# A change to a kernel

A Trainium2 kernel in raw Bass. Each change is traced through the code before it is run; then its result is given, and at the end why.

## The inputs

From the reference program:

~~~python
D_MODEL = 1024
BATCH = 1
SEQ = 256
DEPTH = 1
CHUNK = 64
EPS = 1e-6
GLA_HEADS = 4
GLA_DK = D_MODEL // 2
GLA_DV = D_MODEL
GLA_HK = GLA_DK // GLA_HEADS
GLA_HV = GLA_DV // GLA_HEADS
GLA_GATE_RANK = 16
GLA_GATE_NORMALIZER = 16.0
SSM_EXPAND = 2
SSM_DINNER = SSM_EXPAND * D_MODEL
SSM_HEADDIM = 64
SSM_HEADS = SSM_DINNER // SSM_HEADDIM
SSM_GROUPS = 8
SSM_HPG = SSM_HEADS // SSM_GROUPS
SSM_DSTATE = 128
SSM_CONV = 4
SSM_CONV_DIM = SSM_DINNER + 2 * SSM_GROUPS * SSM_DSTATE
MOE_GROUPS = 4
MOE_EPG = 8
MOE_EXPERTS = MOE_GROUPS * MOE_EPG
MOE_TOPK = 2
MOE_DFF = 256
N_BRANCH = 2
N_MOD = 6
IN_SIZES = (GLA_DK, GLA_DK, GLA_DV, GLA_DV, GLA_GATE_RANK, SSM_DINNER, SSM_CONV_DIM, SSM_HEADS, N_BRANCH * D_MODEL)
D_IN = GLA_DK + GLA_DK + GLA_DV + GLA_DV + GLA_GATE_RANK + SSM_DINNER + SSM_CONV_DIM + SSM_HEADS + N_BRANCH * D_MODEL
kernel_name = 'hybrid_gla_ssd_hmoe_adaln'
~~~

The reference program's inputs, by name, type and shape:

~~~text
x: float32 [1, 256, 1024]
c: float32 [1, 1024]
ada_w: float32 [1, 1024, 6144]
ada_b: float32 [1, 6144]
norm1_g: float32 [1, 1024]
w_in: float32 [1, 1024, 11312]
gla_w_gk2: float32 [1, 16, 512]
gla_b_gk: float32 [1, 512]
gla_norm_g: float32 [1, 256]
conv_w: float32 [1, 4, 4096]
conv_b: float32 [1, 4096]
dt_bias: float32 [1, 32]
a_log: float32 [1, 32]
d_skip: float32 [1, 32]
ssm_norm_g: float32 [1, 2048]
w_oa: float32 [1, 1024, 1024]
w_ob: float32 [1, 2048, 1024]
w_out: float32 [1, 1024, 1024]
norm2_g: float32 [1, 1024]
router_group_w: float32 [1, 1024, 4]
router_group_b: float32 [1, 4]
router_expert_w: float32 [1, 1024, 32]
router_expert_b: float32 [1, 32]
expert_w1: float32 [1, 4, 8, 1024, 256]
expert_w3: float32 [1, 4, 8, 1024, 256]
expert_w2: float32 [1, 4, 8, 256, 1024]
final_norm_g: float32 [1024]
~~~

## The kernel

This version passes the check below. Parts that the changes do not touch are left out, as marked.

~~~python
from contextlib import ExitStack
import concourse.bass as bass
from concourse import mybir
F32, I32 = mybir.dt.float32, mybir.dt.int32
ALU = mybir.AluOpType
ACT = mybir.ActivationFunctionType
AX_X = mybir.AxisListType.X
P = 128
T = 256
TT = T // P
D = 1024
KD = D // P
CH = 64
NC = T // CH
EPS = 1e-6
GH, HK, HV, RANK = 4, 128, 256, 16
SH, SP_, SG, NS = 32, 64, 8, 128
DI = SH * SP_
# ... lines 19 to 25 stand in the diff
               ("dt", SH), ("gate", 2 * D)):
    OFF[_n] = _at
# ... lines 28 to 33 left out
CHUNKS = ([("ada", i) for i in range(4)] + [("xbc", i) for i in range(8)] + [("k", 0), ("q", 0), ("v", 0), ("v", 1)]
# ... lines 35 to 40 left out
MIX = ["cols", "modA"] + [("xT", i) for i in range(4)] + ["small"]
# ... lines 42 to 44 left out
MIX += [("arow", 0, j) for j in range(4)] + [("arow", 1, j) for j in range(4)] + [("cb", 0), ("cb", 1)]
MIX += [("gU", c, hp) for c in range(NC) for hp in range(2)] + [("gO", t, hp) for t in range(TT) for hp in range(2)]
# ... lines 47 to 54 stand in the diff
          router_expert_b, expert_w1, expert_w3, expert_w2, final_norm_g, out):
    with ExitStack() as ctx:
        def sb(name, *dims):
            return ctx.enter_context(nc.sbuf_tensor(name, [P, *dims], F32))
        def sem(name):
            return ctx.enter_context(nc.semaphore(name))
        ring = sb("ring", SLOTS, KD, CW)
        x_sb = sb("x_sb", TT, D)
        hT = sb("hT", KD, T)
        r_k = sb("r_k", 1024)
        r_q = sb("r_q", 1024)
        r_v = sb("r_v", 2048)
# ... lines 67 to 69 left out
        r_bt = sb("r_bt", 2048)
        r_ct = sb("r_ct", 2048)
        r_btm = sb("r_btm", 2048)
        r_lm = sb("r_lm", 4096)
        r_st = sb("r_st", 4096)
        r_pv = sb("r_pv", 3, 512)
        def view(region, pattern, **kw):
            return region[:].rearrange(pattern, **kw)
# ... lines 78 to 88 left out
        xsT = r_lm[:, 2048:4096].rearrange("p (b a t) -> p b a t", b=2, a=4)
# ... lines 90 to 95 stand in the diff
        gsuf_e = r_pv[:, 2, :]
# ... lines 97 to 101 left out
        obT = view(r_lm, "p (m t) -> p m t", m=2 * KD)
# ... lines 103 to 119 stand in the diff
        gk_ls = g_sb[:, 1]
        gk_ls = gk_ls.rearrange("p (t d) -> p t d", t=TT)
# ... lines 122 to 128 stand in the diff
            late[name] = r_btm[:, at:at + size]
            if len(dims) > 1:
                letters = "abc"[:len(dims)]
# ... lines 132 to 145 stand in the diff
        w_down = sb("w_down", 8)
# ... lines 147 to 149 left out
        mod = sb("mod", 48)
        st = sb("st", 16)
        dtb = sb("dtb", 5, TT, SH)
        dt, dA, acum, eacum, dend = (dtb[:, i] for i in range(5))
# ... lines 154 to 168 stand in the diff
        s_dve = sem("s_dve_chain")
        s_act = sem("s_act_chain")
# ... lines 171 to 183 stand in the diff
            return ps[4 + n % 4], 4 + n % 4, n // 4
        def mix_wait(eng, name):
            bank, b, turn = mix(name)
            eng.wait_ge(bank_full[b], turn + 1)
            return bank
        def mix_used(name):
            return bank_free[mix(name)[1]]
        def mix_taken(eng, name):
            _, b, turn = mix(name)
            eng.wait_ge(bank_free[b], turn + 1)
# ... lines 194 to 202 left out
        def unit_taken(eng, name, half):
            _, b, turn = unit(name, half)
            eng.wait_ge(bank_free[b], turn + 1)
        def chunk_used(eng, n):
            kind, i = CHUNKS[n]
            if kind == "ada":
                eng.wait_ge(ada_used, i + 1)
            elif kind == "ob" and i % 2 == 0:
# ... lines 211 to 216 stand in the diff
            return ap.rearrange("p (h q) -> p h q", q=SP_)
# ... lines 218 to 223 stand in the diff
                return w_ob[0, (i % 2) * D:(i % 2 + 1) * D, (i // 2) * CW:(i // 2 + 1) * CW].rearrange(
# ... lines 225 to 228 left out
        def _(sp):
            rowsA = conv_w[0].rearrange("w (t p) -> (w t) p", p=P)
            sp.dma_start(stackA, rowsA).then_inc(s_stack, 16)
            at = 0
# ... lines 233 to 258 left out
            w3v = expert_w3[0].rearrange("g e (k p) f -> (g e) p k f", p=P)
            w2v = expert_w2[0].rearrange("g e (k p) d -> (g e) p k d", p=P)
            for i in range(8):
                mix_taken(sp, ("obT", i))
            def expert(e, u):
                s = (base + u) % SLOTS
                sp.dma_start(ring[:, s, :, 0:FF], w1v[e]).then_inc(slot_full[s], 16)
                sp.dma_start(ring[:, s, :, FF:2 * FF], w3v[e]).then_inc(slot_full[s], 16)
                sp.dma_start(w2_slot[u], w2v[e]).then_inc(w2_full[u], 16)
            for u in range(4):
                chunk_used(sp, base - SLOTS + u)
# ... lines 270 to 278 stand in the diff
            sp.wait_ge(out_done, 16 * TT)
        @block.gpsimd
        def _(pool):
            n = [0]
            def link(ins):
                n[0] += 1
                ins.then_inc(s_pool, 1)
                pool.wait_ge(s_pool, n[0])
            nc.gpsimd.memset(ones[:], 1.0)
# ... lines 288 to 293 stand in the diff
                link(nc.gpsimd.affine_select(out=m, in_=m, compare_op=ALU.is_ge, fill=0.0, base=0,
                                             pattern=[[-CH, 2], [0, w]], channel_multiplier=1))
                link(nc.gpsimd.affine_select(out=m, in_=m, compare_op=ALU.is_ge, fill=0.0, base=CH - 1,
                                             pattern=[[CH, 2], [0, w]], channel_multiplier=-1))
            link(nc.gpsimd.affine_select(out=upto[:], in_=same[:], compare_op=ALU.is_ge, fill=0.0, base=0,
# ... lines 299 to 304 stand in the diff
            pool.wait_ge(eac_done, 1)
# ... lines 306 to 309 left out
            for j in range(4):
# ... lines 311 to 314 left out
                if j >= 2:
                    for t in range(TT):
                        mix_wait(pool, ("diag", j - 2, t))
                    mix_wait(pool, ("U", j - 2, 2))
                src = xs[:, :, j * 512:(j + 1) * 512]
                for t in range(TT):
                    h = slice(8 * j, 8 * j + 8)
                    link(nc.gpsimd.tensor_tensor(heads(xdt[:, b, t]), heads(src[:, t]), over(dt[:, t, h], SP_), ALU.mult))
                    nc.gpsimd.tensor_tensor(heads(xdd[:, b, t]), heads(xdt[:, b, t]), over(dend[:, t, h], SP_),
# ... lines 324 to 331 stand in the diff
            def link(ins):
                n[0] += 1
                ins.then_inc(s_act, 1)
                act.wait_ge(s_act, n[0])
# ... lines 336 to 452 left out
            for i in range(8):
                bank = mix_wait(act, ("obT", i))
# ... lines 455 to 457 left out
                ins.then_inc(mix_used(("obT", i)), 1)
            for t in range(TT):
                unit_taken(act, ("out", 1), t)
            for t in range(TT):
# ... lines 462 to 480 stand in the diff
        @block.vector
        def _(dve):
            n = [0]
            def link(ins):
                n[0] += 1
                ins.then_inc(s_dve, 1)
                dve.wait_ge(s_dve, n[0])
            def rstd(ap, width):
                n_el = ap.free_size()
                m, y, s = (newton[:, i, 0:n_el] for i in range(3))
                if len(ap.shape) == 3:
                    m, y, s = (v.rearrange("p (a b) -> p a b", a=ap.shape[1]) for v in (m, y, s))
                link(nc.vector.tensor_scalar(m, ap, 1.0 / width, EPS, ALU.mult, ALU.add))
                link(nc.vector.tensor_scalar(s.bitcast(I32), m.bitcast(I32), 1, None, ALU.logical_shift_right))
                link(nc.vector.tensor_scalar(y.bitcast(I32), s.bitcast(I32), -1.0, float(0x5F3759DF), ALU.mult, ALU.add))
                for step in range(3):
                    link(nc.vector.tensor_tensor(s, y, y, ALU.mult))
                    link(nc.vector.scalar_tensor_tensor(s, s, -0.5, m, ALU.mult, ALU.mult))
                    link(nc.vector.scalar_tensor_tensor(y if step < 2 else ap, s, 1.5, y, ALU.add, ALU.mult))
# ... lines 500 to 575 left out
            for t in range(TT):
# ... lines 577 to 585 left out
                for j in range(4):
                    bank = mix_wait(dve, ("arow", t, j))
                    ins = nc.vector.tensor_tensor(M[:, t, 8 * j:8 * j + 8], bank[:].rearrange("p (h s) -> p h s", s=CH),
                                                  over(acum[:, t, 8 * j:8 * j + 8], CH), ALU.subtract)
                    ins.then_inc(mix_used(("arow", t, j)), 1)
            for t in range(TT):
                bank = mix_wait(dve, ("cb", t))
                dve.wait_ge(L_done, t + 1)
# ... lines 594 to 599 stand in the diff
                    bank = mix_wait(dve, ("gU", c_, hp))
# ... lines 601 to 655 left out
            dve.wait_ge(y_sq, TT * SG)
            rstd(sss[:, 0], 256)
            for t in range(TT):
# ... lines 659 to 661 left out
                ins.then_inc(ob_done, 1)
            bank = mix_wait(dve, "modB")
            link(nc.vector.tensor_tensor(mod[:, 16:48], bank[:, 0:32], col("ada_b", 16, 32), ALU.add))
# ... lines 665 to 679 stand in the diff
                    unit_taken(dve, ("gate", i), h)
# ... lines 681 to 695 left out
            for i in range(2):
                for t in range(TT):
# ... lines 698 to 702 left out
                    unit_taken(dve, ("out", i), t)
# ... lines 704 to 717 stand in the diff
                                    rb.unsqueeze(1).to_broadcast([P, TT, 36]), ALU.add).then_inc(mix_used("router"), 1)
            mix_taken(dve, "router")
            R = [rt[:, i] for i in range(24)]
            def pick(dst, vals, top, w, tmp):
                link(nc.vector.tensor_tensor(tmp[:, :, 0:w], vals, top.to_broadcast([P, TT, w]), ALU.is_equal))
                link(nc.vector.tensor_tensor(tmp[:, :, 0:w], tmp[:, :, 0:w],
                                             w_down[:, 0:w].unsqueeze(1).to_broadcast([P, TT, w]), ALU.mult))
                link(nc.vector.reduce_max(R[23][:, :, 0:1], tmp[:, :, 0:w], AX_X))
                link(nc.vector.tensor_tensor(dst, tmp[:, :, 0:w], R[23][:, :, 0:1].to_broadcast([P, TT, w]), ALU.is_equal))
# ... lines 727 to 739 left out
            nc.vector.tensor_copy(R[12][:, :, 0:1], R[11][:, :, 0:1]).then_inc(rt_in2, 1)
            pick(R[13], R[10], R[11][:, :, 0:1], EG, R[14])
            dve.wait_ge(rt_e, 1)
            link(nc.vector.reduce_sum(R[15][:, :, 0:1], R[0][:, :, 0:4], AX_X))
            dve.wait_ge(rt_e2, 1)
            link(nc.vector.tensor_scalar(R[16][:, :, 0:1], R[12][:, :, 0:1], 1.0, None, ALU.add))
# ... lines 746 to 784 stand in the diff
        def _(pe):
            def begin(name):
                bank, b, turn = mix(name)
                if turn:
                    pe.wait_ge(bank_free[b], turn)
                return bank
            def full(name):
                return bank_full[mix(name)[1]]
# ... lines 793 to 795 left out
            def mm(o, l, r, start=True, stop=True):
                return nc.tensor.matmul(o, l, r, start=start, stop=stop)
# ... lines 798 to 838 left out
            def transposed(name, pieces, rows=P):
                bank = begin(name)
                at = 0
                for src in pieces:
                    ins = nc.tensor.transpose(bank[:, at:at + P], src, ident[:])
                    at += P
                ins.then_inc(full(name), 1)
# ... lines 846 to 980 left out
            for i in range(4):
# ... lines 982 to 991 left out
                if i == 3:
                    pe.wait_ge(ob_done, TT)
                    for m in range(8):
# ... lines 995 to 1001 stand in the diff
            for i in range(4):
# ... lines 1003 to 1008 left out
            for i in range(2):
                n0, n1 = CHUNK_AT["ob", 2 * i], CHUNK_AT["ob", 2 * i + 1]
                w = [load_wait(n0), load_wait(n1)]
                for half in range(2):
                    bank, b, turn = unit(("ob", i), half)
                    pe.wait_ge(bank_free[b], turn)
                    for a in range(2):
                        m = 2 * half + a
                        for k in range(2 * KD):
                            ins = mm(bank[:, a * T:(a + 1) * T], w[k // KD][:, k % KD, m * P:(m + 1) * P], obT[:, k],
                                     k == 0, k == 2 * KD - 1)
                            if half == 1 and a == 1 and k == KD - 1:
                                ins.then_inc(ob_used, 1)
# ... lines 1022 to 1027 left out
            for i in range(2):
                n = CHUNK_AT["out", i]
# ... lines 1030 to 1036 stand in the diff
            bank = begin("router")
            for t in range(TT):
# ... lines 1039 to 1088 stand in the diff
def kernel(**inputs):
# ... lines 1090 to 1102 left out
~~~

## The check

Each version is built for the chip and then run in the instruction-level simulator with its race detector on. The run must end, and the outputs must be finite and agree with the reference within bounds. A version can fail by a data race, a semaphore race, a deadlock, NaN or inf, wrong values, a read of memory that it has not written, or a refusal by the build. The simulator fills memory that was never written with NaN and refuses most reads of bytes that still belong to an earlier tile.

## Change 1, to the kernel above

~~~diff
--- before.py
+++ after.py
@@ -19,7 +19,8 @@
 CONV_CH, TAPS = DI + 2 * SG * NS, 4
 E, EG, FF = 32, 8, 256
 SLOTS, CW = 4, 512
-W2S = 4
+W = 64
+JOBS = 2 * T // W
 OFF = {}
 _at = 0
 for _n, _w in (("q", 512), ("k", 512), ("v", 1024), ("g", 1024), ("gk", RANK), ("z", DI), ("xbc", CONV_CH),
@@ -47,8 +48,8 @@
 for _j in range(4):
     MIX += [("U", _j, c) for c in range(3)] + [("off", _j, 0), ("off", _j, 1), ("diag", _j, 0), ("diag", _j, 1)]
 MIX += [("oaT", i) for i in range(4)] + [("obT", i) for i in range(8)]
-MIX += ["modB"] + [("gtb", w, h) for w in range(2) for h in range(2)]
-MIX += [("x2T", i) for i in range(4)] + ["router"]
+MIX += ["modB"] + [("gtb", w, h) for w in range(4) for h in range(2)]
+MIX += [("x2T", i) for i in range(4)] + ["router", "pos"]
 MIX_AT = {n: i for i, n in enumerate(MIX)}
 def trunk(nc, x, c, ada_w, ada_b, norm1_g, w_in, gla_w_gk2, gla_b_gk, gla_norm_g, conv_w, conv_b, dt_bias, a_log,
           d_skip, ssm_norm_g, w_oa, w_ob, w_out, norm2_g, router_group_w, router_group_b, router_expert_w,
@@ -90,6 +91,7 @@
         M = view(r_lm, "p (t h s) -> p t h s", t=TT, h=SH)
         rhsL = r_st[:, 0:2048].rearrange("p (h s) -> p h s", h=SH)
         gla_st = view(r_st, "p (c h v) -> p c h v", c=NC, h=GH)
+        zeros = r_st[:, 2048:2048 + D]
         gateT = view(r_st, "p (m t) -> p m t", m=2 * KD)
         gk_abs = r_pv[:, 0, :]
         gk_sp = r_pv[:, 1, :]
@@ -103,17 +105,21 @@
         mT = view(r_bt, "p (m t) -> p m t", m=KD)
         gt1b = view(r_k, "p d -> p d")
         gt2b = view(r_q, "p d -> p d")
+        s2b, sh2b = r_ct[:, 0:D], r_ct[:, D:2 * D]
         diag = r_pv[:, 0:2, :]
         m_tmp = r_pv[:, 2, :]
-        x2n = view(r_v, "p (t d) -> p t d", t=TT)
+        h2 = view(r_v, "p (t d) -> p t d", t=TT)
         w2z = view(r_z, "p (b k d) -> p b k d", b=2, k=2)
         w2x = view(r_xs, "p (b k d) -> p b k d", b=2, k=2)
         w2_slot = [w2z[:, 0], w2z[:, 1], w2x[:, 0], w2x[:, 1]]
-        fng = r_ct[:, 0:1024]
-        hid_s, hid_p, hid_w = r_lm[:, 0:512], r_lm[:, 512:1024], r_lm[:, 1024:1024 + T]
-        moe_dg = r_lm[:, 1536:2048].rearrange("p (b t q) -> p b t q", b=2, t=TT) if False else r_lm[:, 3072:3584].rearrange(
-            "p (b t q) -> p b t q", b=2, t=TT)
-        hid = r_lm[:, 2048:3072].rearrange("p (b f t) -> p b f t", b=2, f=2)
+        fng = r_k[:, 0:D]
+        sq_d = r_bt[:, 0:D]
+        pickS = r_bt[:, D:D + 2 * TT * 2 * W].rearrange("p (b t e r) -> p b t e r", b=2, t=TT, e=2)
+        hsel = r_lm[:, 0:2 * KD * 2 * W].rearrange("p (b k e r) -> p b k e r", b=2, k=KD, e=2)
+        hid_s = r_lm[:, 2048:2048 + 4 * W].rearrange("p (b f) -> p b f", b=2)
+        hid = r_lm[:, 2304:2304 + 4 * W].rearrange("p (b f) -> p b f", b=2)
+        y_row = r_st[0:W, 0:2 * D].rearrange("p (b d) -> p b d", b=2)
+        y_two = view(r_lm, "p (t c d) -> p t c d", t=TT, c=2)
         stackA, stackB = r_z[:, 2048:2176], r_z[:, 2176:2304]
         wsm = r_z[:, 2304:2304 + KD * (RANK + SH)].rearrange("p (k n) -> p k n", k=KD)
         gkT, wgk2 = r_z[0:RANK + 1, 2688:2688 + T], r_z[0:RANK + 1, 2944:2944 + 512]
@@ -122,7 +128,9 @@
         late = {}
         at = 0
         for name, dims in (("wr", (KD, 36)), ("rb", (36,)), ("lg", (TT, 36)), ("rt", (24, TT, 8)), ("rt4", (TT, 4, EG)),
-                           ("comb", (TT, E))):
+                           ("mask", (TT, E)), ("rank1", (TT, E)), ("ohG", (2 * TT, E)), ("ohx", (2 * TT, E)),
+                           ("cnt", (4, E)), ("jv", (6, JOBS)), ("jp", (TT, JOBS)),
+                           ("ix", (8, 2 * TT)), ("ints", (16,))):
             size = 1
             for d in dims:
                 size *= d
@@ -132,14 +140,20 @@
                 late[name] = late[name].rearrange("p (" + " ".join(letters) + ") -> p " + " ".join(letters),
                                                   **dict(zip(letters, dims)))
             at += size
-        wr, rb, lg, rt, rt4, comb = (late[k] for k in ("wr", "rb", "lg", "rt", "rt4", "comb"))
+        wr, rb, lg, rt, rt4, mask, rank1, ohG, ohx, cnt, jv, jp, ix = (late[k] for k in (
+            "wr", "rb", "lg", "rt", "rt4", "mask", "rank1", "ohG", "ohx", "cnt", "jv", "jp", "ix"))
+        jt = hT[:].rearrange("p k t -> p (k t)")[:, 0:3 * JOBS * E].rearrange("p (a b) -> p a b", b=E)
+        jobs_i = late["ints"][:, 0:JOBS + 1].bitcast(I32)
+        rows_i = late["ints"][:, 12:16].bitcast(I32)
         sq = sb("sq", 256)
         newton = sb("newton", 3, 16)
-        sq_d = r_ct[:, 1024:2048]
         ident = sb("ident", P)
         same = sb("same", P)
         upto = sb("upto", P)
         after = sb("after", P)
+        earlier = sb("earlier", P)
+        count = sb("count", W + 1)
+        count0, count1 = count[:, 0:W], count[:, 1:W + 1]
         upto1 = sb("upto1", CH)
         inch = sb("inch", 2, P)
         ones = sb("ones", P)
@@ -154,15 +168,20 @@
         dt_abs = sb("dt_abs", TT, SH)
         cdec = sb("cdec", NC, SH)
         gdec = sb("gdec", GH, NC)
-        gss = sb("gss", 2, TT, GH)
-        sss = sb("sss", 2, TT, SG)
+        gss = sb("gss", 1, TT, GH)
+        sss = sb("sss", 1, TT, SG)
         ps = [ctx.enter_context(nc.psum_tensor(f"ps{i}", [P, 512], F32)) for i in range(8)]
         slot_full = [sem(f"slot_full{i}") for i in range(SLOTS)]
-        slot_free = [sem(f"slot_free{i}") for i in range(SLOTS)]
         bank_full = [sem(f"bank_full{i}") for i in range(8)]
         bank_free = [sem(f"bank_free{i}") for i in range(8)]
-        w2_full = [sem(f"w2_full{i}") for i in range(W2S)]
-        w2_free = [sem(f"w2_free{i}") for i in range(W2S)]
+        w2_full, up_full, silu_up, hid_ok, down_full, y_lo, y_hi, y_stored = (
+            [sem(f"{n}{i}") for i in range(4)] for n in ("w2_full", "up_full", "silu_up", "hid_ok", "down_full", "y_lo",
+                                                         "y_hi", "y_stored"))
+        pick_ok, sel_full, sel_taken = ([sem(f"{n}{i}") for i in range(2)] for n in ("pick_ok", "sel_full", "sel_taken"))
+        (jobs_ok, x_free, x_loaded, x_pick, x_sel, x_taken, x_up, x_silu, x_hid, x_down, x_lo, x_hi, x_stored, moe_done,
+         rows_ok, y_two_ok, y_sum, rows_zeroed) = (sem(n) for n in (
+            "jobs_ok x_free x_loaded x_pick x_sel x_taken x_up x_silu x_hid x_down x_lo x_hi x_stored moe_done "
+            "rows_ok y_two_ok y_sum rows_zeroed").split())
         s_stack, s_x, s_small, s_rows, s_wr, s_fng = (sem(n) for n in ("s_stack", "s_x", "s_small", "s_rows", "s_wr", "s_fng"))
         s_const = sem("s_const")
         s_pool = sem("s_pool_chain")
@@ -171,13 +190,13 @@
         (x_sq, xn_done, cols_done, cact_done, hT_done, sm_done, a_exp, dt_sp, dA_done, ones_done, conv_step,
          conv_done, silu_done, gk_in, gk_l, gk_done, gsuf_done, kdec_done, gdec_done, ac_done, eac_done,
          rhs_done, seg_unused, L_done, M_done, gO_sq, oa_done, xdt_done, xdd_done, skip_done, y_done, y_sq,
-         ob_done, mod_done, diag_done, x2_done, x2_sq, x2n_done, rt_in, rt_e, rt_in2, rt_e2, comb_done,
-         combT_done, hs_done, hp_done, hw_done, dg_done, hid_done, y_moe, x3_sq, fin_done, out_done, ada_used, moe_h, ob_used,
+         ob_done, mod_done, diag_done, x2_done, x2_sq, x2n_done, rt_in, rt_e, rt_in2, rt_e2, mask_ok,
+         hs_done, hp_done, hw_done, dg_done, hid_done, y_moe, x3_sq, fin_done, out_done, ada_used, moe_h, ob_used,
          y_evac,) = (sem(n) for n in (
             "x_sq xn_done cols_done cact_done hT_done sm_done a_exp dt_sp dA_done ones_done conv_step "
             "conv_done silu_done gk_in gk_l gk_done gsuf_done kdec_done gdec_done ac_done eac_done rhs_done "
             "seg_unused L_done M_done gO_sq oa_done xdt_done xdd_done skip_done y_done y_sq ob_done mod_done "
-            "diag_done x2_done x2_sq x2n_done rt_in rt_e rt_in2 rt_e2 comb_done combT_done hs_done hp_done hw_done dg_done "
+            "diag_done x2_done x2_sq x2n_done rt_in rt_e rt_in2 rt_e2 mask_ok hs_done hp_done hw_done dg_done "
             "hid_done y_moe x3_sq fin_done out_done ada_used moe_h ob_used y_evac ").split())
         def mix(name):
             n = MIX_AT[name]
@@ -211,6 +230,10 @@
                 eng.wait_ge(ob_used, i // 2 + 1)
             else:
                 unit_wait(eng, (kind, i // 2 if kind == "ob" else i), 1)
+        def wait_turn(eng, sems, i, c, per=1):
+            v = (i + (c // len(sems) + 1)) * per
+            if not isinstance(v, int) or v > 0:
+                eng.wait_ge(sems[c % len(sems)], v)
         def col(name, i=0, n=1):
             return cols[:, COL[name] + i:COL[name] + i + n]
         def heads(ap):
@@ -218,6 +241,7 @@
         def over(ap, n):
             return ap.unsqueeze(len(ap.shape)).to_broadcast([*ap.shape, n])
         w_in2, ada2 = w_in[0], ada_w[0]
+        y_rows = nc.dram_tensor("y_rows", [(E + JOBS) * W, D], F32, kind="Internal").ap()
         def chunk_src(kind, i):
             w, at = {"ada": (ada2, 0), "oa": (w_oa[0], 0), "out": (w_out[0], 0)}.get(kind, (w_in2, OFF.get(kind, 0)))
             if kind == "ob":
@@ -270,9 +294,28 @@
                 expert(u, u)
             with sp.Fori(1, E // 4) as i:
                 for u in range(4):
-                    sp.wait_ge(slot_free[(base + u) % SLOTS], i)
-                    sp.wait_ge(w2_free[u], i)
+                    wait_turn(sp, up_full, i, u - 4)
+                    wait_turn(sp, down_full, i, u - 4)
                     expert(i * 4 + u, u)
+            for k in range(4):
+                sp.wait_ge(y_stored[k], 16 * (E // 4))
+            sp.wait_ge(jobs_ok, 1)
+            sp.wait_ge(rows_zeroed, 16 * (JOBS * W // P))
+            sp.sem_inc(x_free, 1)
+            extra = sp.value_load(jobs_i[0:1, JOBS:JOBS + 1], min_val=0, max_val=JOBS)
+            with sp.If(extra > 0):
+                with sp.Fori(1, extra + 1) as j:
+                    sp.wait_ge(x_free, j)
+                    e = sp.value_load(jobs_i[0:1, bass.ds(j - 1, 1)], min_val=0, max_val=E - 1)
+                    sp.dma_start(ring[:, 0, :, 0:FF], w1v[e]).then_inc(x_loaded, 16)
+                    sp.dma_start(ring[:, 0, :, FF:2 * FF], w3v[e]).then_inc(x_loaded, 16)
+                    sp.dma_start(w2_slot[0], w2v[e]).then_inc(x_loaded, 16)
+                    sp.wait_ge(x_lo, j)
+                    sp.wait_ge(x_hi, j)
+                    sp.dma_start(y_rows[bass.ds(j * W + (E - 1) * W, W), :], y_row[:, 0]).then_inc(x_stored, 16)
+                    sp.wait_ge(x_stored, j * 16)
+                    sp.sem_inc(x_free, 1)
+            sp.sem_inc(moe_done, 1)
             for t in range(TT):
                 sp.wait_ge(fin_done, t + 1)
                 sp.dma_start(out[0, t * P:(t + 1) * P, :], x_sb[:, t]).then_inc(out_done, 16)
@@ -288,6 +331,9 @@
             nc.gpsimd.memset(ident[:], 0.0)
             nc.gpsimd.memset(inch[:], 1.0)
             link(nc.gpsimd.memset(same[:], 1.0))
+            link(nc.gpsimd.memset(zeros, 0.0))
+            for i in range(JOBS * W // P):
+                pool.dma_start(y_rows[E * W + i * P:E * W + (i + 1) * P, :], zeros).then_inc(rows_zeroed, 16)
             link(nc.gpsimd.affine_select(out=ident[:], in_=ident[:], compare_op=ALU.not_equal, fill=1.0, base=0,
                                          pattern=[[-1, P]], channel_multiplier=1))
             for m, w in ((same[:].rearrange("p (j t) -> p j t", j=2), CH), (inch[:], P)):
@@ -299,6 +345,11 @@
                                          pattern=[[1, P]], channel_multiplier=-1))
             link(nc.gpsimd.affine_select(out=after[:], in_=same[:], compare_op=ALU.is_ge, fill=0.0, base=-1,
                                          pattern=[[-1, P]], channel_multiplier=1))
+            link(nc.gpsimd.memset(earlier[:], 1.0))
+            link(nc.gpsimd.affine_select(out=earlier[:], in_=earlier[:], compare_op=ALU.is_ge, fill=0.0, base=-1,
+                                         pattern=[[1, P]], channel_multiplier=-1))
+            link(nc.gpsimd.iota(count[:], pattern=[[1, W + 1]], base=0, channel_multiplier=0,
+                                allow_small_or_imprecise_dtypes=True))
             link(nc.gpsimd.iota(w_down[:], pattern=[[-1, 8]], base=8, channel_multiplier=0,
                                 allow_small_or_imprecise_dtypes=True))
             nc.gpsimd.tensor_tensor(upto1[:], upto[:, 0:CH], upto[:, CH:P], ALU.add).then_inc(s_const, 1)
@@ -324,8 +375,17 @@
                                             ALU.mult).then_inc(xdd_done, 1)
                     nc.gpsimd.tensor_tensor(heads(src[:, t]), heads(src[:, t]), over(rows[:, 2, h], SP_),
                                             ALU.mult).then_inc(skip_done, 1)
-            mix_wait(pool, ("off", 3, 1))
+            for t in range(TT):
+                unit_taken(pool, ("out", 1), t)
             pool.dma_start(fng, final_norm_g.partition_broadcast(P)).then_inc(s_fng, 16)
+            pool.wait_ge(rows_ok, 1)
+            pool.wait_ge(moe_done, 1)
+            for t in range(TT):
+                for c_ in range(2):
+                    pool.indirect_dma_start(
+                        out=y_two[:, t, c_], out_offset=None, in_=y_rows[:, :],
+                        in_offset=bass.IndirectOffsetOnAxis(ap=rows_i[:, 2 * t + c_:2 * t + c_ + 1], axis=0)
+                    ).then_inc(y_two_ok, 16)
         @block.scalar
         def _(act):
             n = [0]
@@ -462,19 +522,61 @@
                 if t:
                     act.wait_ge(x2_sq, t)
                 nc.scalar.activation(sq_d, x_sb[:, t], ACT.Square, accum_out=st[:, 2 + t:3 + t]).then_inc(x2_sq, 1)
+            for i in range(4):
+                bank = mix_wait(act, ("x2T", i))
+                nc.scalar.copy(hT[:, 2 * i:2 * i + 2].rearrange("p k t -> p (k t)"), bank[:]).then_inc(
+                    mix_used(("x2T", i)), 1)
             act.wait_ge(rt_in, 1)
             nc.scalar.activation(rt[:, 0, :, 0:4], rt[:, 0, :, 0:4], ACT.Exp).then_inc(rt_e, 1)
             act.wait_ge(rt_in2, 1)
             nc.scalar.activation(rt[:, 12, :, 0:1], rt[:, 12, :, 0:1], ACT.Exp).then_inc(rt_e2, 1)
-            with act.Fori(0, E // 4) as i:
-                for u in range(4):
-                    e = i * 4 + u
-                    act.wait_ge(moe_h, e + 1)
-                    act.wait_ge(hid_done, e + 1)
-                    nc.scalar.activation(hid_s, ps[4][:], ACT.Silu).then_inc(hs_done, 1)
-            act.wait_ge(y_moe, 1)
-            for t in range(TT):
-                act.wait_ge(y_evac, t + 1)
+            def take_selected(i, d):
+                wait_turn(act, sel_full, i, d)
+                for k in range(2):
+                    ins = nc.scalar.copy(hsel[:, d % 2, 4 * k:4 * k + 4].rearrange("p k e r -> p (k e r)"), ps[6 + k][:])
+                ins.then_inc(sel_taken[d % 2], 1)
+            def silu_of(i, c_):
+                wait_turn(act, up_full, i, c_)
+                wait_turn(act, hid_ok, i, c_ - 2)
+                nc.scalar.activation(hid_s[:, c_ % 2], ps[c_ % 2][:, 0:2 * W], ACT.Silu).then_inc(silu_up[c_ % 4], 1)
+            def output_low(i, c_, e):
+                wait_turn(act, down_full, i, c_)
+                wait_turn(act, y_stored, i, c_ - 2, 16)
+                nc.scalar.copy(y_row[:, c_ % 2, 0:512], ps[2 + 2 * (c_ % 2)][0:W, :]).then_inc(y_lo[c_ % 4], 1)
+                wait_turn(act, y_lo, i, c_)
+                wait_turn(act, y_hi, i, c_)
+                act.dma_start(y_rows[bass.ds(e * W, W), :], y_row[:, c_ % 2]).then_inc(y_stored[c_ % 4], 16)
+            def four_experts(i, last=False):
+                for q in range(2):
+                    c_ = 2 * q
+                    if not (last and q == 1):
+                        take_selected(i, q + 1)
+                    silu_of(i, c_ + 1)
+                    output_low(i, c_, i * 4 + c_)
+                    if not (last and q == 1):
+                        silu_of(i, c_ + 2)
+                    output_low(i, c_ + 1, i * 4 + (c_ + 1))
+            take_selected(0, 0)
+            silu_of(0, 0)
+            four_experts(0)
+            with act.Fori(1, E // 4 - 1) as i:
+                four_experts(i)
+            four_experts(E // 4 - 1, last=True)
+            act.wait_ge(jobs_ok, 1)
+            extra = act.value_load(jobs_i[0:1, JOBS:JOBS + 1], min_val=0, max_val=JOBS)
+            with act.If(extra > 0):
+                with act.Fori(1, extra + 1) as j:
+                    act.wait_ge(x_sel, j)
+                    for k in range(2):
+                        ins = nc.scalar.copy(hsel[:, 0, 4 * k:4 * k + 4, 0, :], ps[6 + k][:, 0:4 * W].rearrange(
+                            "p (k r) -> p k r", k=4))
+                    ins.then_inc(x_taken, 1)
+                    act.wait_ge(x_up, j)
+                    nc.scalar.activation(hid_s[:, 0], ps[0][:, 0:2 * W], ACT.Silu).then_inc(x_silu, 1)
+                    act.wait_ge(x_down, j)
+                    nc.scalar.copy(y_row[:, 0, 0:512], ps[2][0:W, :]).then_inc(x_lo, 1)
+            for t in range(TT):
+                act.wait_ge(y_sum, t + 1)
                 if t:
                     act.wait_ge(x3_sq, t)
                 nc.scalar.activation(sq_d, x_sb[:, t], ACT.Square, accum_out=st[:, 4 + t:5 + t]).then_inc(x3_sq, 1)
@@ -594,6 +696,7 @@
                 Mt = M[:, t].rearrange("p (g r) s -> p g r s", g=SG)
                 cb = bank[:].rearrange("p (g s) -> p g s", g=SG).unsqueeze(2).to_broadcast([P, SG, 4, CH])
                 nc.vector.tensor_tensor(Mt, Mt, cb, ALU.mult).then_inc(mix_used(("cb", t)), 1)
+            dve.wait_ge(rows_zeroed, 16 * (JOBS * W // P))
             mix_taken(dve, "gdec")
             for c_ in range(NC):
                 for hp in range(2):
@@ -665,15 +768,15 @@
             nc.vector.scalar_tensor_tensor(mod[:, 32:40], mod[:, 32:40], 1.0, col("norm2", 0, 8), ALU.add,
                                            ALU.mult).then_inc(mix_used("modB"), 1)
             mix_taken(dve, "modB")
-            for w in range(2):
+            for w in range(4):
                 for h in range(2):
-                    at = (16, 40)[w] + 4 * h
+                    at = (16, 24, 32, 40)[w] + 4 * h
                     nc.vector.tensor_tensor(diag[:, h].rearrange("p (k q) -> p k q", k=4),
                                             ident[:].unsqueeze(1).to_broadcast([P, 4, P]), over(mod[:, at:at + 4], P),
                                             ALU.mult).then_inc(diag_done, 1)
                 for h in range(2):
                     bank = mix_wait(dve, ("gtb", w, h))
-                    nc.vector.tensor_copy((gt1b, gt2b)[w][:, h * 512:(h + 1) * 512], bank[:]).then_inc(
+                    nc.vector.tensor_copy((gt1b, sh2b, s2b, gt2b)[w][:, h * 512:(h + 1) * 512], bank[:]).then_inc(
                         mix_used(("gtb", w, h)), 1)
             for i in range(4):
                 for h in range(2):
@@ -704,14 +807,8 @@
             dve.wait_ge(x2_sq, TT)
             rstd(st[:, 2:4], D)
             for t in range(TT):
-                nc.vector.tensor_scalar(x2n[:, t], x_sb[:, t], st[:, 2 + t:3 + t], None, ALU.mult).then_inc(x2n_done, 1)
-            for i in range(4):
-                bank = mix_wait(dve, ("x2T", i))
-                for a in range(2):
-                    k = 2 * i + a
-                    ins = nc.vector.tensor_scalar(hT[:, k], bank[:, a * T:(a + 1) * T], mod[:, 32 + k:33 + k],
-                                                  mod[:, 24 + k:25 + k], ALU.mult, ALU.add)
-                ins.then_inc(mix_used(("x2T", i)), 1)
+                link(nc.vector.scalar_tensor_tensor(h2[:, t], x_sb[:, t], st[:, 2 + t:3 + t], s2b, ALU.mult, ALU.mult))
+                nc.vector.tensor_tensor(h2[:, t], h2[:, t], sh2b, ALU.add).then_inc(x2n_done, 1)
             bank = mix_wait(dve, "router")
             dve.wait_ge(s_wr, 64)
             nc.vector.tensor_tensor(lg, bank[:, 0:TT * 36].rearrange("p (t n) -> p t n", t=TT),
@@ -746,39 +843,110 @@
             link(nc.vector.tensor_tensor(R[16][:, :, 0:1], R[16][:, :, 0:1], R[15][:, :, 0:1], ALU.mult))
             link(nc.vector.reciprocal(R[17][:, :, 0:1], R[16][:, :, 0:1]))
             link(nc.vector.tensor_tensor(R[18][:, :, 0:1], R[17][:, :, 0:1], R[12][:, :, 0:1], ALU.mult))
-            link(nc.vector.tensor_tensor(R[8], R[8], R[17][:, :, 0:1].to_broadcast([P, TT, EG]), ALU.mult))
-            link(nc.vector.tensor_tensor(R[13], R[13], R[18][:, :, 0:1].to_broadcast([P, TT, EG]), ALU.mult))
             link(nc.vector.tensor_tensor(R[19], R[8], R[13], ALU.add))
-            nc.vector.tensor_tensor(comb.rearrange("p t (g e) -> p t g e", g=4), over(R[2][:, :, 0:4], EG),
-                                    R[19].unsqueeze(2).to_broadcast([P, TT, 4, EG]), ALU.mult).then_inc(comb_done, 1)
-            dve.wait_ge(comb_done, 1)
-            with dve.Fori(0, E // 4) as i:
-                for u in range(4):
-                    e = i * 4 + u
-                    for t in range(TT):
-                        ins = nc.vector.tensor_scalar(moe_dg[:, u % 2, t], ident[:], comb[:, t, bass.ds(e, 1)], None, ALU.mult)
-                    ins.then_inc(dg_done, 1)
-                    dve.wait_ge(moe_h, e + 1)
-                    nc.vector.tensor_copy(hid_w, ps[6][:, 0:T]).then_inc(hw_done, 1)
-                    dve.wait_ge(hw_done, e + 1)
-                    nc.vector.tensor_tensor(hid_p.rearrange("p (f t) -> p f t", f=2), ps[5][:].rearrange(
-                        "p (f t) -> p f t", f=2), hid_w.unsqueeze(1).to_broadcast([P, 2, T]), ALU.mult).then_inc(hp_done, 1)
-                    dve.wait_ge(hp_done, e + 1)
-                    dve.wait_ge(hs_done, e + 1)
-                    nc.vector.tensor_tensor(hid[:, u % 2].rearrange("p f t -> p (f t)"), hid_p, hid_s, ALU.mult
-                                            ).then_inc(hid_done, 1)
-            dve.wait_ge(y_moe, 1)
-            for t in range(TT):
-                if t:
-                    dve.wait_ge(y_evac, t)
-                link(nc.vector.tensor_tensor(m_tmp, ps[2 * t][:], gt2b[:, 0:512], ALU.mult))
-                link(nc.vector.tensor_tensor(x_sb[:, t, 0:512], x_sb[:, t, 0:512], m_tmp, ALU.add))
-                link(nc.vector.tensor_tensor(m_tmp, ps[2 * t + 1][:], gt2b[:, 512:], ALU.mult))
-                nc.vector.tensor_tensor(x_sb[:, t, 512:], x_sb[:, t, 512:], m_tmp, ALU.add).then_inc(y_evac, 1)
-            dve.wait_ge(x3_sq, TT)
-            rstd(st[:, 4:6], D)
+            nc.vector.tensor_tensor(mask.rearrange("p t (g e) -> p t g e", g=4), over(R[2][:, :, 0:4], EG),
+                                    R[19].unsqueeze(2).to_broadcast([P, TT, 4, EG]), ALU.mult).then_inc(mask_ok, 1)
+            bank = mix_wait(dve, "pos")
+            dve.wait_ge(mask_ok, 1)
+            nc.vector.scalar_tensor_tensor(rank1, bank[:, 0:TT * E].rearrange("p (t e) -> p t e", t=TT), 1.0, mask,
+                                           ALU.add, ALU.mult)
+            link(nc.vector.tensor_copy(cnt[:, 0], bank[:, TT * E:(TT + 1) * E]))
+            def pick(i, d, pair):
+                wait_turn(dve, sel_full, i, d - 2)
+                nc.vector.tensor_tensor(pickS[:, d % 2], over(rank1[:, :, bass.ds(pair * 2, 2)], W),
+                                        count1.unsqueeze(1).unsqueeze(1).to_broadcast([P, TT, 2, W]),
+                                        ALU.is_equal).then_inc(pick_ok[d % 2], 1)
+            pick(0, 0, 0)
+            pick(0, 1, 1)
+            need, upto_e, before_e = cnt[:, 1], cnt[:, 2], cnt[:, 3]
+            link(nc.vector.tensor_scalar(need, cnt[:, 0], W + 0.5, None, ALU.is_ge))
+            for n_w in range(2, T // W):
+                link(nc.vector.scalar_tensor_tensor(need, cnt[:, 0], n_w * W + 0.5, need, ALU.is_ge, ALU.add))
+            link(nc.vector.tensor_tensor_scan(upto_e, need, need, 0.0, ALU.add, ALU.bypass))
+            link(nc.vector.tensor_tensor(before_e, upto_e, need, ALU.subtract))
+            wide = lambda ap: ap.unsqueeze(1).to_broadcast([P, JOBS, E])
+            nth = over(count0[:, 0:JOBS], E)
+            of_job, tmp_j, tmp_k = (jt[:, i * JOBS:(i + 1) * JOBS] for i in range(3))
+            link(nc.vector.tensor_tensor(of_job, wide(before_e), nth, ALU.is_le))
+            link(nc.vector.tensor_tensor(tmp_j, wide(upto_e), nth, ALU.is_gt))
+            link(nc.vector.tensor_tensor(of_job, of_job, tmp_j, ALU.mult))
+            link(nc.vector.tensor_tensor(tmp_j, of_job, wide(count0[:, 0:E]), ALU.mult))
+            link(nc.vector.reduce_sum(jv[:, 0], tmp_j, AX_X))
+            link(nc.vector.tensor_tensor(tmp_k, of_job, wide(before_e), ALU.mult))
+            link(nc.vector.reduce_sum(jv[:, 1], tmp_k, AX_X))
+            link(nc.vector.tensor_tensor(jv[:, 2], count1[:, 0:JOBS], jv[:, 1], ALU.subtract))
+            for t in range(TT):
+                link(nc.vector.tensor_tensor(tmp_j, of_job, wide(rank1[:, t]), ALU.mult))
+                link(nc.vector.reduce_sum(jv[:, 3], tmp_j, AX_X))
+                link(nc.vector.scalar_tensor_tensor(jp[:, t], jv[:, 2], -float(W), jv[:, 3], ALU.mult, ALU.add))
+            nc.vector.tensor_copy(jobs_i[:, 0:JOBS], jv[:, 0])
+            nc.vector.tensor_copy(jobs_i[:, JOBS:JOBS + 1], upto_e[:, E - 1:E]).then_inc(jobs_ok, 1)
+            for c_, hot in enumerate((R[8], R[13])):
+                for t in range(TT):
+                    link(nc.vector.tensor_tensor(ohG[:, 2 * t + c_].rearrange("p (g e) -> p g e", g=4),
+                                                 over(R[2][:, t, 0:4], EG),
+                                                 hot[:, t].unsqueeze(1).to_broadcast([P, 4, EG]), ALU.mult))
+            by_tok = lambda ap: ap.unsqueeze(1).to_broadcast([P, 2 * TT, E])
+            ohx4 = ohx.rearrange("p (t c) e -> p t c e", t=TT)
+            ohG4 = ohG.rearrange("p (t c) e -> p t c e", t=TT)
+            link(nc.vector.tensor_tensor(ohx4, ohG4, rank1.unsqueeze(2).to_broadcast([P, TT, 2, E]), ALU.mult))
+            link(nc.vector.reduce_sum(ix[:, 0], ohx, AX_X))
+            link(nc.vector.tensor_tensor(ohx, ohG, by_tok(count0[:, 0:E]), ALU.mult))
+            link(nc.vector.reduce_sum(ix[:, 1], ohx, AX_X))
+            link(nc.vector.tensor_tensor(ohx, ohG, by_tok(before_e), ALU.mult))
+            link(nc.vector.reduce_sum(ix[:, 2], ohx, AX_X))
+            link(nc.vector.tensor_scalar(ix[:, 3], ix[:, 0], W + 0.5, None, ALU.is_ge))
+            link(nc.vector.scalar_tensor_tensor(ix[:, 4], ix[:, 2], float(E - 1), ix[:, 1], ALU.add, ALU.subtract))
+            link(nc.vector.tensor_tensor(ix[:, 4], ix[:, 4], ix[:, 3], ALU.mult))
+            link(nc.vector.tensor_tensor(ix[:, 4], ix[:, 4], ix[:, 1], ALU.add))
+            link(nc.vector.scalar_tensor_tensor(ix[:, 4], ix[:, 4], float(W), ix[:, 0], ALU.mult, ALU.add))
+            link(nc.vector.tensor_scalar(ix[:, 4], ix[:, 4], -1.0, None, ALU.add))
+            nc.vector.tensor_copy(rows_i, ix[:, 4]).then_inc(rows_ok, 1)
+            def hidden(i, c_):
+                wait_turn(dve, silu_up, i, c_)
+                nc.vector.tensor_tensor(hid[:, c_ % 2], ps[c_ % 2][:, 2 * W:4 * W], hid_s[:, c_ % 2], ALU.mult).then_inc(
+                    hid_ok[c_ % 4], 1)
+            def output_high(i, c_):
+                wait_turn(dve, down_full, i, c_)
+                wait_turn(dve, y_stored, i, c_ - 2, 16)
+                nc.vector.tensor_copy(y_row[:, c_ % 2, 512:], ps[3 + 2 * (c_ % 2)][0:W, :]).then_inc(y_hi[c_ % 4], 1)
+            def four_experts(i, last=False):
+                for q in range(2):
+                    c_ = 2 * q
+                    if not last:
+                        pick(i, q + 2, i * 2 + (q + 2))
+                    hidden(i, c_ + 1)
+                    output_high(i, c_)
+                    if not (last and q == 1):
+                        hidden(i, c_ + 2)
+                    output_high(i, c_ + 1)
+            hidden(0, 0)
+            four_experts(0)
+            with dve.Fori(1, E // 4 - 1) as i:
+                four_experts(i)
+            four_experts(E // 4 - 1, last=True)
+            dve.wait_ge(jobs_ok, 1)
+            extra = dve.value_load(jobs_i[0:1, JOBS:JOBS + 1], min_val=0, max_val=JOBS)
+            with dve.If(extra > 0):
+                with dve.Fori(1, extra + 1) as j:
+                    dve.wait_ge(x_free, j)
+                    nc.vector.tensor_tensor(pickS[:, 0, :, 0, :], jp[:, :, bass.ds(j - 1, 1)].to_broadcast([P, TT, W]), count1.unsqueeze(1).to_broadcast([P, TT, W]), ALU.is_equal
+                        ).then_inc(x_pick, 1)
+                    dve.wait_ge(x_silu, j)
+                    nc.vector.tensor_tensor(hid[:, 0], ps[0][:, 2 * W:4 * W], hid_s[:, 0], ALU.mult).then_inc(x_hid, 1)
+                    dve.wait_ge(x_down, j)
+                    nc.vector.tensor_copy(y_row[:, 0, 512:], ps[3][0:W, :]).then_inc(x_hi, 1)
+            for t in range(TT):
+                dve.wait_ge(y_two_ok, 32 * (t + 1))
+                link(nc.vector.tensor_scalar(y_two[:, t, 0], y_two[:, t, 0], R[17][:, t, 0:1], None, ALU.mult))
+                link(nc.vector.scalar_tensor_tensor(y_two[:, t, 0], y_two[:, t, 1], R[18][:, t, 0:1], y_two[:, t, 0],
+                                                    ALU.mult, ALU.add))
+                link(nc.vector.tensor_tensor(y_two[:, t, 0], y_two[:, t, 0], gt2b, ALU.mult))
+                nc.vector.tensor_tensor(x_sb[:, t], x_sb[:, t], y_two[:, t, 0], ALU.add).then_inc(y_sum, 1)
             dve.wait_ge(s_fng, 16)
             for t in range(TT):
+                dve.wait_ge(x3_sq, t + 1)
+                rstd(st[:, 4 + t:5 + t], D)
                 nc.vector.scalar_tensor_tensor(x_sb[:, t], x_sb[:, t], st[:, 4 + t:5 + t], fng, ALU.mult,
                                                ALU.mult).then_inc(fin_done, 1)
         @block.tensor
@@ -995,7 +1163,7 @@
                         transposed(("obT", m), [z_tm[:, t, (2 * m + a) * P:(2 * m + a + 1) * P] for a in range(2)
                                                 for t in range(TT)])
             modulation(4, 12, "modB")
-            for w in range(2):
+            for w in range(4):
                 for h in range(2):
                     pe.wait_ge(diag_done, 2 * w + h + 1)
                     mm(begin(("gtb", w, h))[:], ones[:], diag[:, h]).then_inc(full(("gtb", w, h)), 1)
@@ -1030,7 +1198,7 @@
                 close(("out", i), n, token_major(("out", i), n, mT))
             pe.wait_ge(x2n_done, TT)
             for i in range(4):
-                transposed(("x2T", i), [x2n[:, t, (2 * i + a) * P:(2 * i + a + 1) * P] for a in range(2) for t in range(TT)])
+                transposed(("x2T", i), [h2[:, t, (2 * i + a) * P:(2 * i + a + 1) * P] for a in range(2) for t in range(TT)])
             for i in range(4):
                 mix_taken(pe, ("x2T", i))
             pe.wait_ge(s_wr, 64)
@@ -1039,50 +1207,80 @@
                 for k in range(KD):
                     ins = mm(bank[:, t * 36:(t + 1) * 36], hT[:, k, t * P:(t + 1) * P], wr[:, k], k == 0, k == KD - 1)
             ins.then_inc(full("router"), 1)
-            mix_taken(pe, "router")
+            pe.wait_ge(mask_ok, 1)
+            bank = begin("pos")
+            mm(bank[:, 0:E], earlier[:], mask[:, 0])
+            mm(bank[:, E:2 * E], earlier[:], mask[:, 1], True, False)
+            mm(bank[:, E:2 * E], ones[:], mask[:, 0], False, True)
+            mm(bank[:, 2 * E:3 * E], ones[:], mask[:, 0], True, False)
+            mm(bank[:, 2 * E:3 * E], ones[:], mask[:, 1], False, True).then_inc(full("pos"), 1)
+            mix_taken(pe, ("x2T", 3))
+            for i in range(2):
+                for t in range(TT):
+                    unit_taken(pe, ("out", i), t)
             base = len(CHUNKS)
-            def up(e, s, k, given, par):
-                pe.wait_ge(slot_full[s], k)
-                pe.wait_ge(hid_done, given)
+            def gather(onehots, w, sel):
+                for k in range(KD):
+                    for t in range(TT):
+                        ins = mm(ps[6 + k // 4][:, (k % 4) * w:(k % 4 + 1) * w], h2[:, t, k * P:(k + 1) * P],
+                                 onehots[:, t], t == 0, t == TT - 1)
+                ins.then_inc(sel, 1)
+            def up(s, bank, rows_, done):
                 for m in range(4):
-                    bank = ps[4 + m // 2]
-                    for kk in range(KD):
-                        ins = mm(bank[:, (m % 2) * T:(m % 2 + 1) * T], ring[:, s, kk, m * P:(m + 1) * P], hT[:, kk],
-                                 kk == 0, kk == KD - 1)
-                ins.then_inc(slot_free[s], 1)
-                pe.wait_ge(dg_done, e)
-                mm(ps[6][:, 0:T], ones[:], moe_dg[:, par].rearrange("p t q -> p (t q)")).then_inc(moe_h, 1)
-            def before(s):
-                return 16 * len([i for i in range(base) if i % SLOTS == s])
-            def down(w2, full_at, hid_at, par, first=False, last=False):
-                pe.wait_ge(w2_full[w2], full_at)
-                pe.wait_ge(hid_done, hid_at)
-                for t in range(TT):
-                    for n in range(2):
-                        for f in range(2):
-                            ins = mm(ps[2 * t + n][:], hid[:, par, f, t * P:(t + 1) * P],
-                                     w2_slot[w2][:, f, n * 512:(n + 1) * 512], first and f == 0, last and f == 1)
-                ins.then_inc(w2_free[w2], 1)
-            for i in range(2):
-                for t in range(TT):
-                    unit_taken(pe, ("out", i), t)
-            def up_static(e):
-                s = (base + e) % SLOTS
-                up(e + 1, s, before(s) + 32 * (e // 4 + 1), e + 1, e % 2)
-            up_static(0)
-            up_static(1)
-            down(0, 16, 2, 0, first=True)
-            with pe.Fori(0, 7) as i:
-                for u in range(4):
-                    e1 = 2 + u
-                    s = (base + e1) % SLOTS
-                    up(i * 4 + (e1 + 1), s, i * 32 + (before(s) + 32 * (e1 // 4 + 1)), i * 4 + (e1 + 1), e1 % 2)
-                    down((e1 - 1) % 4, i * 16 + 16 * ((e1 - 1) // 4 + 1), i * 4 + (e1 + 1), (e1 - 1) % 2)
-            for e in (30, 31):
-                up_static(e)
-                down((e - 1) % 4, 16 * ((e - 1) // 4 + 1), e + 1, (e - 1) % 2)
-            down(3, 16 * 8, E + 1, 1, last=True)
-            mm(ps[7][:, 0:1], ident[:], ones[:, 0:1]).then_inc(y_moe, 1)
+                    for k in range(KD):
+                        ins = mm(bank[:, m * W:(m + 1) * W], ring[:, s, k, m * P:(m + 1) * P], rows_[:, k], k == 0,
+                                 k == KD - 1)
+                ins.then_inc(done, 1)
+            def down(w2, hidden_, banks, done):
+                for n in range(2):
+                    for f in range(2):
+                        ins = mm(banks[n][0:W, :], hidden_[:, f * W:(f + 1) * W], w2[:, f, n * 512:(n + 1) * 512], f == 0,
+                                 f == 1)
+                ins.then_inc(done, 1)
+            def select(i, d):
+                wait_turn(pe, pick_ok, i, d)
+                wait_turn(pe, sel_taken, i, d - 1)
+                gather(pickS[:, d % 2], 2 * W, sel_full[d % 2])
+            def up_of(i, c_):
+                s = (base + c_) % SLOTS
+                before = 16 * len([n for n in range(base) if n % SLOTS == s])
+                pe.wait_ge(slot_full[s], i * 32 + (before + 32 * (c_ // 4 + 1)))
+                wait_turn(pe, sel_taken, i, c_ // 2)
+                wait_turn(pe, hid_ok, i, c_ - 2)
+                up(s, ps[c_ % 2], hsel[:, (c_ // 2) % 2, :, c_ % 2], up_full[c_ % 4])
+            def down_of(i, c_):
+                wait_turn(pe, w2_full, i, c_, 16)
+                wait_turn(pe, hid_ok, i, c_)
+                wait_turn(pe, y_lo, i, c_ - 2)
+                wait_turn(pe, y_hi, i, c_ - 2)
+                down(w2_slot[c_ % 4], hid[:, c_ % 2], ps[2 + 2 * (c_ % 2):4 + 2 * (c_ % 2)], down_full[c_ % 4])
+            def four_experts(i, last=False):
+                for q in range(2):
+                    c_ = 2 * q
+                    if not (last and q == 1):
+                        select(i, q + 1)
+                    up_of(i, c_ + 1)
+                    down_of(i, c_)
+                    if not (last and q == 1):
+                        up_of(i, c_ + 2)
+                    down_of(i, c_ + 1)
+            select(0, 0)
+            up_of(0, 0)
+            four_experts(0)
+            with pe.Fori(1, E // 4 - 1) as i:
+                four_experts(i)
+            four_experts(E // 4 - 1, last=True)
+            pe.wait_ge(jobs_ok, 1)
+            extra = pe.value_load(jobs_i[0:1, JOBS:JOBS + 1], min_val=0, max_val=JOBS)
+            with pe.If(extra > 0):
+                with pe.Fori(1, extra + 1) as j:
+                    pe.wait_ge(x_pick, j)
+                    gather(pickS[:, 0, :, 0], W, x_sel)
+                    pe.wait_ge(x_taken, j)
+                    pe.wait_ge(x_loaded, j * 48)
+                    up(0, ps[0], hsel[:, 0, :, 0], x_up)
+                    pe.wait_ge(x_hid, j)
+                    down(w2_slot[0], hid[:, 0], ps[2:4], x_down)
 _INS = ["x", "c", "ada_w", "ada_b", "norm1_g", "w_in", "gla_w_gk2", "gla_b_gk", "gla_norm_g", "conv_w", "conv_b",
         "dt_bias", "a_log", "d_skip", "ssm_norm_g", "w_oa", "w_ob", "w_out", "norm2_g", "router_group_w",
         "router_group_b", "router_expert_w", "router_expert_b", "expert_w1", "expert_w3", "expert_w2", "final_norm_g"]
~~~

### Trace

1. Hunks in order.
 - Constants: `W = 64`, `JOBS = 8`; `W2S` goes.
 - MIX: `gtb` grows from 4 to 8 entries, `"pos"` is added (banks ps[4..7]).
 - Views: `zeros` in r_st; `s2b`, `sh2b` in r_ct; `h2` in r_v; `fng` in r_k; `sq_d`, `pickS` in r_bt; `hsel`, `hid_s`, `hid`, `y_two` in r_lm; `y_row` in r_st.
 - Late tensors in r_btm; `jt` in hT; new `earlier`, `count`; smaller `gss`, `sss`; new semaphores.
 - DRAM `y_rows`, (32+8)*64 = 2560 rows.
 - SP: expert loads on new waits, extra jobs, `moe_done`.
 - Pool: zeros, masks, four indirect gathers on `y_two_ok`.
 - ACT, DVE, PE: expert pipeline, routing positions, extra jobs, final sum.

2. Late region: wr 288, rb 36, lg 72, rt 384, rt4 64, mask 64, rank1 64, ohG 128, ohx 128, cnt 128, jv 48, jp 16, ix 32, ints 16 sum to 1468, within the 2048 of r_btm. `jt` takes 768 of the 2048 elements of hT. `hsel` is 2048, `hid_s` ends at 2304, `hid` at 2560, in r_lm of 4096. `pickS` spans 1024 to 1536. New buffers add 772 B less the small cuts in `gss` and `sss`; the total cannot be formed from printed lines.

3. Is `zeros` overwritten too early? Pool links the memset, then issues four DMAs, 64 counts. DVE has `dve.wait_ge(rows_zeroed, 16 * (JOBS * W // P))` before the gU work that uses the upper half of r_st. `rhsL` stops at 2048. Closed for printed writers.

4. Gate rows. For w = 0..3, DVE writes both `diag` halves, PE waits `diag_done` 2w+h+1, and DVE waits for both banks before the next w. Offsets 16, 24, 32, 40 match gt1b, sh2b, s2b, gt2b. Are `s2b` copies complete before DVE reads them? `rstd(st[:, 2:4], D)` links later DVE instructions. The Trainium skill's PSUM page calls the VectorE queue strict FIFO, and those links wait on completion of later work. `h2` then equals x*rstd*s2b+sh2b, with the first operation linked.

5. hT is now filled by ACT from x2T: four banks, two k each, and PE waits `mix_taken` for all four. `jt` overwrites hT only after DVE has waited for the router bank full. `fng` overwrites gt1b after both ("out", 1) units are taken. Which instruction carries those increments is in left-out lines.

6. Positions. `earlier[k,m]` is 1 for m > k, so the pos matmul gives an exclusive count; t = 1 adds all of t = 0. `rank1 = (pos+1)*mask` waits on `mask_ok`. The count columns 64:96 sum both halves. The groups in the bank are issued one after another, so each `start` clears no open sum. DVE reads pos before `pick_ok`, and PE waits `pick_ok` before its next writes to ps[6] and ps[7]. Banks 4 and 5 come later still.

7. Pairs. i = 0: DVE picks 0 and 1 beforehand, then 2 and 3; i = 6 picks 14 and 15; the last trip picks none. PE select(i,1) waits pick_ok[1] >= i+1 and sel_taken[0] >= i+1; select(i,2) waits pick_ok[0] >= i+2, which pick(i,2) supplies. `pick(i,2)` needs sel_full[0] >= i+1, given by the previous trip's select(·,2) or the start. Does ACT overwrite an `hsel` half in use? Pair 2 reuses half 0; select 2 is issued after up 0 and up 1, and the TensorE page has matmuls completing in program order. Closed by `wait_turn(act, sel_full, i, d)`.

8. The gather has a 2-D output of 128 columns and moving operand `[P, 2, 64]`: equal element counts, contiguous, 4*128 = 512 per bank. Whether the builder demands equal ranks is not printed, so it counts only as a residual risk.

9. Expert pipeline. PE issues up 1, down 0, up 2, down 1, up 3, down 2, up 4, down 3. up 4 waits slot_full at i*32+before+64, the next trip's load. `hid` half c%2 is rewritten after up c, issued after down c-2. `hid_s` is guarded by `hid_ok` c-2. ACT reads columns 0:128 of ps[c%2] and DVE reads 128:256 only after `silu_up`, so the shared bank is not read by both at once.

10. Can the cross waits close a circle? ACT output_low(0) waits y_hi(0); DVE reaches it after hidden(1), needing silu 1, which ACT has already issued. DVE output_high(1) follows hidden(2), needing silu 2, placed before ACT output_low(1). The last trip leaves out the c = 4 steps on all three engines. No circle.

11. Output storage. For c = 0, y_stored[2] >= 16*i is the previous trip's store; at i = 0 it is skipped. Each semaphore gets 8 stores, 128 counts, matching SP's wait. A second store on y_stored[k] comes only after ACT waited for the first through output_low(c+2), so those stores never overlap on one semaphore.

12. Extra jobs. Count 65 gives need 1, before b. Rank 65 gives row (b+31)*64+64 = (32+b)*64; job j = b+1 stores at j*64+31*64, the same row. Rank offset is 65-64 = 1, matching count1. 512 assignments need at most 7 jobs. The x_ chain is ordered by `x_free`; x_loaded waits the full 48*j.

13. Are the gathers ordered after their source and scratch? Pool waits `rows_ok` and `moe_done`; SP raises the latter after y_stored, rows_zeroed and any x_stored. y_two over hsel and hid is therefore safe, and all 2560 rows were written.

14. Do the gathers' completions identify themselves? Pool runs `for t`, `for c_`, and issues four indirect DMAs with no wait between them, all `.then_inc(y_two_ok, 16)`. The total is 64. DVE runs `dve.wait_ge(y_two_ok, 32 * (t + 1))`: t = 0 wants 32, t = 1 wants 64. The intermediate 32 is meant as gathers (0,0) and (0,1). The DMA page says each SDMA engine posts its own increment and that two in-flight DMAs sharing a semaphore can fill each other's count. For example 12 from (0,0), 12 from (0,1) and 8 from (1,0) make 32 while parts of `y_two[:, 0]` have not landed. That page also denies that a queue orders completions. The DVE multiply then reads `y_two[:, t, 0]`. Only 64 is unambiguous.

15. Does some other wait repair t = 0? Before it DVE has only expert and job waits, all before the gathers. None closes it. The ambiguity does not depend on routing.

16. Final norm: x3_sq t+1 precedes each rstd, and sq_d in r_bt is reused behind `x3_sq`. Sound.

17. Ranking: the expert pipeline and job arithmetic hold. The intermediate wait on `y_two_ok` is the definite fault among printed lines, open on every run; the rank of the gather operand and hidden lines are smaller doubts. The forecast is a semaphore race at `dve.wait_ge(y_two_ok, 32 * (t + 1))`.

Verdict before the run: it fails with a semaphore race (chance of passing: 32 in 100).

### Result

The version failed with a semaphore race.

~~~text
SemaphoreRace: DVE (I-2031) waits for semaphore $173 y_two_ok >= 32, which can be met by Pool (I-399) (incremented it to 16), Pool (I-402) (incremented it to 32) and also by Pool (I-405) (incremented it to 48), Pool (I-408) (incremented it to 64): on hardware the wait may pass after either.
~~~

## Trying a fix

Step 14 found it: the message's Pool I-399, I-402, I-405 and I-408 are the four gathers, and DVE I-2031 is the t = 0 wait for 32. The repair can wait for all 64 counts; one changed line does this without a second semaphore.

~~~diff
--- before.py
+++ after.py
@@ -938,5 +938,5 @@
                     nc.vector.tensor_copy(y_row[:, 0, 512:], ps[3][0:W, :]).then_inc(x_hi, 1)
             for t in range(TT):
-                dve.wait_ge(y_two_ok, 32 * (t + 1))
+                dve.wait_ge(y_two_ok, 32 * TT)
                 link(nc.vector.tensor_scalar(y_two[:, t, 0], y_two[:, t, 0], R[17][:, t, 0:1], None, ALU.mult))
                 link(nc.vector.scalar_tensor_tensor(y_two[:, t, 0], y_two[:, t, 1], R[18][:, t, 0:1], y_two[:, t, 0],
~~~

Both trips now wait for 64, the sum of four increments of 16, so no gather is left over to stand in for another. Pool issues all four without waiting for DVE, so the larger count brings no circle. No space or semaphore is added. The final norm waits on increments that one compute engine makes in order. The remaining risk is a fault later in the run that the first one hid. Chance of passing: 85 in 100.

The patched version passed the check.

The run confirms that one full wait of 64 satisfies the check; it was not run on a chip. The patch cures the fault but adds more order than needed: the t = 0 sum also waits for the t = 1 gathers, so that overlap is given up. The forecast's "The final norm waits on increments that one compute engine makes in order" omits `dve.wait_ge(s_fng, 16)`, whose increment comes from a DMA. Its "without waiting for DVE" is too broad as well: before the gathers Pool waits for `rows_ok`, which DVE raises, and for `moe_done`, which SP raises after stores that need DVE's work. DVE does all of that before its wait on `y_two_ok`, so there is still no circle.

## Why change 1 failed

The deciding rule is on the Trainium skill's DMA page: a DMA's 16 counts come from engines that finish independently, so with several DMAs in flight on one semaphore a count below their total does not say which of them landed. Nothing orders the increments of I-405 and I-408 after the wait for 32 or after the increments that it was meant to count. Before the change DVE had no gathers to wait for: it read the expert sums from PSUM after `y_moe`. A chip could be harmed too, since the same page reports stale reads on trn2 when two DMAs in flight shared a semaphore.

The trace in hindsight. The trace's forecast was right. Steps 14 and 15 decided it and hold: the first names the partial wait, and the second finds no other DVE wait that repairs it. Recounted, four gathers give 64, the late tensors sum to 1468, and `y_rows` has 2560 rows. Step 8's doubt about the gather's operand ranks is settled, since the patched version passed with those lines unchanged, and so is step 2's open space total as far as the build goes. Step 5 rested partly on left-out lines for the ("out", 1) increments.

To carry over. When several DMAs in flight increment one semaphore, check every wait below their full total: it does not say which of them landed. Either wait for the full total, or give a group that is waited for separately a semaphore of its own and wait for that group's full count, or issue the later DMAs only after that wait or after the counted ones have landed.
